# A change to a kernel

A Trainium2 kernel in raw Bass. Each change is traced through the code before it is run; then its result is given, and at the end why.

## The inputs

From the reference program:

~~~python
D_MODEL = 1024
BATCH = 1
SEQ = 128
DEPTH = 2
DEC_BATCH = 1
DEC_SEQ = 256
PAST_LEN = 128
GRID_W = 64
POS_BASE = 10000.0
N_MIXERS = 2
N_LAYERS_A = (DEPTH + 1) // 2
N_LAYERS_B = DEPTH // 2
N_DIR = 2
CHUNK = 64
HA = 8
DKA = 128
DVA = 128
CONV_K = 3
HB = 8
DKB = 128
DVB = 128
N_EXPERTS = 16
N_GROUPS = 4
EXP_PER_GROUP = N_EXPERTS // N_GROUPS
TOP_K = 2
D_FF = 512
EPS = 1e-6
PA = 2 * HA * DKA + 2 * HA * DVA + 2 * N_DIR * HA
CONV_CH = 2 * HA * DKA + HA * DVA
PB = 2 * HB * DKB + 2 * HB * DVB + 2 * N_DIR * HB
kernel_name = "bidir_gdn_mlstm_prefix_diffusion_step"
~~~

The reference program's inputs, by name, type and shape:

~~~text
x_prompt: float32 [1, 128, 1024]
x_sample: float32 [1, 256, 1024]
state_gdn_S: float32 [1, 1, 2, 8, 128, 128]
state_mlstm_C: float32 [1, 1, 2, 8, 128, 128]
state_mlstm_n: float32 [1, 1, 2, 8, 128]
state_mlstm_m: float32 [1, 1, 2, 8]
c: float32 [1, 1024]
c_ctx: float32 [1024]
ada_w: float32 [2, 1024, 6144]
ada_b: float32 [2, 6144]
norm1_g: float32 [2, 1024]
norm2_g: float32 [2, 1024]
gdn_w_in: float32 [1, 1024, 4128]
gdn_conv_w: float32 [1, 3, 3072]
gdn_a_log: float32 [1, 2, 8]
gdn_dt_bias: float32 [1, 2, 8]
gdn_norm_g: float32 [1, 128]
gdn_w_out: float32 [1, 1024, 1024]
mlstm_w_in: float32 [1, 1024, 4128]
mlstm_gate_b: float32 [1, 2, 2, 8]
mlstm_norm_g: float32 [1, 128]
mlstm_w_out: float32 [1, 1024, 1024]
router_w: float32 [1024, 16]
router_bias: float32 [16]
exp_w_gate: float32 [2, 16, 1024, 512]
exp_w_up: float32 [2, 16, 1024, 512]
exp_w_down: float32 [2, 16, 512, 1024]
final_norm_g: float32 [1024]
~~~

## The kernel

This version passes the check below. Parts that the changes do not touch are left out, as marked.

~~~python
from contextlib import ExitStack
import concourse.bass as bass
import numpy as np
from concourse import mybir
F32 = mybir.dt.float32
I32 = mybir.dt.int32
U32 = mybir.dt.uint32
ALU = mybir.AluOpType
ACT = mybir.ActivationFunctionType
AX_X = mybir.AxisListType.X
P = 128
D = 1024
KD = D // P
T_PROMPT = 128
T_SAMPLE = 256
T = T_PROMPT + T_SAMPLE
NT = T // P
DEPTH = 2
H = 8
N_DIR = 2
# ... lines 21 to 27 left out
FF = 512
# ... lines 29 to 32 left out
LEVELS = 6
SLOT = 4096
ADA_BLOCKS = DEPTH * 6 * D // 512
# ... lines 36 to 39 left out
C_ID = 0
# ... lines 41 to 57 left out
    same = (j // CHUNK) == (i // CHUNK)
    for d in range(N_DIR):
        before = (j <= i) if d == 0 else (j >= i)
        c[:, C_INCL + d * P:C_INCL + (d + 1) * P] = same & before
        for lev in range(LEVELS):
# ... lines 63 to 92 left out
    def __init__(self, eng, sem, base=0, turn=None, per=0):
        self.eng, self.sem, self.base, self.turn, self.per, self.n = eng, sem, base, turn, per, 0
# ... lines 95 to 100 left out
def wait_turn(eng, sem, value, held, held_value):
    if not isinstance(value, int):
        value = eng.snap(eng.to_reg(value))
    eng.wait_ge(held, held_value)
    eng.wait_ge(sem, value)
def program(nc, a):
    with ExitStack() as ctx:
        def sb(name, shape, dt=F32):
            return ctx.enter_context(nc.sbuf_tensor(name, shape, dt))
        def sem(name):
            return ctx.enter_context(nc.semaphore(name))
        def dram(name, shape, dt=F32):
            return nc.dram_tensor(name, shape, dt, kind="Internal").ap()
        bank = ctx.enter_context(nc.psum_tensor("bank", [P, 8, 512], F32))
        slot = sb("slot", [P, 6, SLOT])
        const = sb("const", [P, C_ALL])
        xT = sb("xT", [P, KD, T])
        hnT = sb("hnT", [P, KD, T])
        yT = sb("yT", [P, KD, T])
        mod = sb("mod", [P, DEPTH, 6, KD, 2])
        gain = sb("gain", [P, 2 * DEPTH, KD, 2])
        norm_g = sb("norm_g", [P, 2 * DEPTH + 1, KD])
# ... lines 123 to 128 stand in the diff
        router = sb("router", [P, KD, E])
        router_b = sb("router_b", [P, E])
# ... lines 131 to 137 stand in the diff
            lo = at[0]
            at[0] += n
            assert at[0] <= SCR, at[0]
            return scr[:, lo:lo + n]
        def units(x):
# ... lines 143 to 148 stand in the diff
        gate_z = take(T)
        square = take(2 * T).rearrange("p (s t) -> p s t", s=2)
# ... lines 151 to 160 left out
        Dm = slot[:, 5, 0:NU * P]
        DT = slot[:, 5, NU * P:2 * NU * P]
        X = slot[:, 5, 2 * NU * P:3 * NU * P]
        nwT = slot[:, 5, 3 * NU * P:4 * NU * P]
        kbT = slot[:, 5, 4 * NU * P:5 * NU * P]
        LT = slot[:, 1, 0:NU * P]
        qnT = slot[:, 1, NU * P:NU * P + T]
# ... lines 168 to 174 stand in the diff
        hn_d = [dram(f"hn_d{i}", [T, D]) for i in range(DEPTH)]
        list_d = [dram(f"list_d{i}", [N_PASSES * P, 2]) for i in range(DEPTH)]
        out_d = [dram(f"out_d{i}", [2 * T, D]) for i in range(DEPTH)]
        ident = const[:, C_ID:C_ID + P]
        ones = const[:, C_ONES:C_ONES + P]
        eps_col = const[:, C_EPS:C_EPS + 1]
        incl = const[:, C_INCL:C_INCL + N_DIR * P].rearrange("p (d i) -> p d i", d=N_DIR)
        def level_mask(lev):
# ... lines 183 to 196 stand in the diff
        hn_scaled = sem("hn_scaled")
        hn_ready = sem("hn_ready")
# ... lines 199 to 201 left out
        rows_out = sem("rows_out")
        cols_mm = sem("cols_mm")
        cols_ready = sem("cols_ready")
        wout_in = sem("wout_in")
        delta_mm = sem("delta_mm")
# ... lines 207 to 212 stand in the diff
                nc.scalar.activation(yT[:, k, :], xT[:, k, :], ACT.Square).then_inc(sq_ready, 1)
            act.wait_ge(ss_ready, n + 1)
# ... lines 215 to 218 left out
            if n < 2 * DEPTH:
                layer, sub = n // 2, n % 2
                for k in range(KD):
                    act.wait_ge(hn_scaled, 2 * (n * KD + k + 1))
                    for g, lo, hi in SPANS:
                        nc.scalar.activation(hnT[:, k, lo:hi], hnT[:, k, lo:hi], ACT.Identity,
                                             bias=mod[:, layer, 3 * sub, k, g:g + 1]).then_inc(hn_ready, 1)
# ... lines 226 to 238 left out
        def residual_dve(dve, n):
            layer, sub = n // 2, n % 2
            for c in range(KD):
                dve.wait_ge(delta_mm, n * KD + c + 1)
                for g, lo, hi in SPANS:
                    nc.vector.scalar_tensor_tensor(
                        out=xT[:, c, lo:hi], in0=bank[:, c, lo:hi], scalar=mod[:, layer, 3 * sub + 2, c, g:g + 1],
                        in1=xT[:, c, lo:hi], op0=ALU.mult, op1=ALU.add).then_inc(moved, 1)
# ... lines 247 to 278 left out
        def gdn_gates_act(act):
# ... lines 280 to 284 left out
            nc.scalar.activation(W[2], W[1], ACT.Ln, bias=ones[0:R, 0:1]).then_inc(gate_act, 1)
            nc.scalar.activation(row_bias[:, 4:5], row_bias[:, 0:1], ACT.Exp).then_inc(gate_act, 1)
            nc.scalar.activation(W[3], bank[0:R, 1, 0:T], ACT.Exp, scale=-1.0).then_inc(gate_act, 1)
# ... lines 288 to 291 left out
            nc.scalar.activation(cols.rearrange("p q t r -> p (q t r)")[:, 0:4 * NT * R],
                                 bank[:, 2, 0:4 * NT * R], ACT.Copy).then_inc(cols_ready, 1)
        def gdn_gates_dve(dve, step):
            dve.wait_ge(gate_mm, 1)
            nc.vector.tensor_scalar(W[0], bank[0:R, 0, 0:T], row_bias[:, 1:2], None, ALU.add).then_inc(gate_dve, 1)
# ... lines 297 to 310 left out
        def mlstm_gates_act(act):
# ... lines 312 to 316 left out
            nc.scalar.activation(W[3], W[2], ACT.Ln, bias=ones[0:R, 0:1]).then_inc(gate_act, 1)
# ... lines 318 to 322 left out
            nc.scalar.activation(cols.rearrange("p q t r -> p (q t r)")[:, 0:2 * NT * R],
                                 bank[:, 2, 0:2 * NT * R], ACT.Copy).then_inc(cols_ready, 1)
        A0, G0 = 7, 3
        def mlstm_gates_dve(dve, step):
            dve.wait_ge(gate_mm, 2)
            step(nc.vector.tensor_scalar(W[0], bank[0:R, 0, 0:T], row_bias[:, 2:3], None, ALU.add))
            nc.vector.tensor_scalar(W[1], bank[0:R, 1, 0:T], row_bias[:, 3:4], None, ALU.add).then_inc(gate_dve, 1)
# ... lines 330 to 366 left out
        g_w = sem("g_w")
# ... lines 368 to 397 left out
        g_ssb = sem("g_ssb")
        g_o = sem("g_o")
# ... lines 400 to 405 stand in the diff
            kind, d, _ = CHAINS[ch]
            if kind == "s":
# ... lines 408 to 421 left out
        def gdn_pe(pe):
# ... lines 423 to 428 stand in the diff
                    mm.then_inc(g_proj, 1)
# ... lines 430 to 433 left out
                for t in range(NT):
                    mm = nc.tensor.transpose(bank[:, 4, t * P:(t + 1) * P], qkv[:, 2, t * P:(t + 1) * P], ident)
                mm.then_inc(g_tr, 1)
                pe.wait_ge(g_qk, h * 2 + 2)
# ... lines 438 to 443 stand in the diff
                    mm = nc.tensor.matmul(bank[:, 6 + u // NT, t * P:(t + 1) * P], knT[:, t * P:(t + 1) * P],
                                          kbT[:, u * P:(u + 1) * P], start=True, stop=True)
                mm.then_inc(g_kk, 1)
                for t in range(NT):
# ... lines 448 to 453 stand in the diff
                    for t in range(NT):
                        u = g * NT + t
                        mm = nc.tensor.transpose(bank[:, 4 + g, t * P:(t + 1) * P], DT[:, u * P:(u + 1) * P], ident)
                    mm.then_inc(g_ips, 1)
                for lev in range(1, LEVELS):
                    pe.wait_ge(g_lev, h * 5 + lev)
                    for g in range(N_DIR):
                        pe.wait_ge(g_inv, h * 14 + 2 * lev + g + 1)
# ... lines 462 to 466 left out
                    for g in range(N_DIR):
                        pe.wait_ge(g_x, h * 10 + 2 * (lev - 1) + g + 1)
                        for t in range(NT):
                            us = slice((g * NT + t) * P, (g * NT + t + 1) * P)
                            if lev < LEVELS - 1:
                                nc.tensor.matmul(bank[:, 4 + g, t * P:(t + 1) * P], DT[:, us], X[:, us],
                                                 start=True, stop=True)
# ... lines 474 to 479 stand in the diff
                        us = slice((g * NT + t) * P, (g * NT + t + 1) * P)
# ... lines 481 to 493 left out
                for j in range(4):
                    now = [x for x in STEPS if x[1] == j]
                    for ch, _, v, _ in now:
# ... lines 497 to 500 left out
                        if j > 0:
                            pe.wait_ge(g_ssb, h * 10 + STATE_AT[(ch, j - 1)] + 1)
# ... lines 503 to 518 left out
                    for ch, _, v, s in now:
# ... lines 520 to 525 left out
                        if j % 2 == 1:
# ... lines 527 to 536 stand in the diff
                    act.wait_ge(g_proj, h * 4 + s + 1)
                    nc.scalar.activation(qkv[:, s, :], bank[:, s, 0:T], ACT.Identity,
                                         scale=conv_w[:, bass.ds(h, 1), 1, s]).then_inc(g_mid, 1)
# ... lines 540 to 552 left out
                act.wait_ge(cols_ready, 1)
                nc.scalar.activation(hcol[:, :, :].rearrange("p q (d t) -> p q t d", d=N_DIR),
                                     cols[:, :, :, :].rearrange("p q t (d h) -> p q t d h", h=H)[:, :, :, :, bass.ds(h, 1)]
                                     .rearrange("p q t d h -> p q t (d h)"), ACT.Copy).then_inc(g_col, 1)
# ... lines 557 to 560 left out
                for g in range(N_DIR):
                    act.wait_ge(g_ips, h * 22 + g + 1)
                    nc.scalar.activation(Dm[:, g * T:(g + 1) * T], bank[:, 4 + g, 0:T], ACT.Copy).then_inc(g_inv, 1)
                for lev in range(1, LEVELS):
# ... lines 565 to 570 stand in the diff
                                         scale=-1.0).then_inc(g_w2, 1)
                for ch, j, v, _ in STEPS:
# ... lines 573 to 576 left out
                    nc.scalar.activation(vnew[r:r + CHUNK, u * P:(u + 1) * P], bank[r:r + CHUNK, CHAIN_BANK[ch], 0:P],
                                         ACT.Copy).then_inc(g_vsb, 1)
                act.wait_ge(g_o, h * 2 + 1)
                nc.scalar.activation(square[:, 0, :], bank[:, 2, 0:T], ACT.Square).then_inc(g_ors, 1)
                act.wait_ge(g_o, h * 2 + 2)
                nc.scalar.activation(rs[:, 0, :], bank[:, 3, 0:T], ACT.Ln, bias=eps_col,
                                     scale=1.0 / P).then_inc(g_ors, 1)
                act.wait_ge(g_ors, h * 3 + 2)
                nc.scalar.activation(rs[:, 0, :], rs[:, 0, :], ACT.Exp, scale=-0.5).then_inc(g_ors, 1)
        def gdn_dve(dve):
            with dve.Fori(0, H) as h:
# ... lines 588 to 616 left out
                for g in range(N_DIR):
                    v3 = DT[:, g * T:(g + 1) * T].rearrange("p (t i) -> p t i", t=NT)
                    nc.vector.scalar_tensor_tensor(out=v3, in0=v3, scalar=-1.0,
                                                   in1=ident.unsqueeze(1).to_broadcast([P, NT, P]),
                                                   op0=ALU.mult, op1=ALU.add).then_inc(g_inv, 1)
# ... lines 622 to 633 left out
                nc.vector.tensor_tensor(dirs(AT), bank[:, 2, 0:T].unsqueeze(1).to_broadcast([P, N_DIR, T]), dirs(EM),
                                        ALU.mult).then_inc(g_at, 1)
                for lev in range(1, LEVELS):
                    for g in range(N_DIR):
                        gs = slice(g * T, (g + 1) * T)
                        dve.wait_ge(g_ips, h * 22 + 2 + 4 * (lev - 1) + 2 + g + 1)
                        if lev < LEVELS - 1:
# ... lines 641 to 646 stand in the diff
                    kind, d, cs = CHAINS[ch]
# ... lines 648 to 653 left out
                    if old is None:
                        nc.vector.tensor_copy(new, src).then_inc(g_ssb, 1)
                    else:
                        if j == 0:
                            dve.wait_ge(g_state, h * 16 + 16)
                        else:
                            dve.wait_ge(g_ssb, h * 10 + STATE_AT[(ch, j - 1)] + 1)
                        nc.vector.scalar_tensor_tensor(out=new, in0=old, scalar=decay_b[:, end:end + 1], in1=src,
                                                       op0=ALU.mult, op1=ALU.add).then_inc(g_ssb, 1)
# ... lines 663 to 673 stand in the diff
            with pool.Fori(0, H) as h:
                pool.wait_ge(g_col, h * 2 + 2)
                em4 = EM.rearrange("p (d t i) -> p d t i", d=N_DIR, t=NT)
                nc.gpsimd.tensor_tensor(em4, rows_b[:, 0, :, :].rearrange("p d (t i) -> p d t i", t=NT),
                                        hcol[:, 0, :].rearrange("p (d t o) -> p d t o", d=N_DIR, o=1)
                                        .to_broadcast([P, N_DIR, NT, P]), ALU.subtract).then_inc(g_arg, 1)
# ... lines 680 to 682 left out
                nc.gpsimd.tensor_tensor(em4, em4, incl.rearrange("p d (o i) -> p d o i", o=1)
                                        .to_broadcast([P, N_DIR, NT, P]), ALU.mult).then_inc(g_em, 1)
                pool.wait_ge(g_lt, h + 1)
                for lev in range(1, LEVELS):
                    nc.gpsimd.tensor_tensor(
                        levT[:, lev - 1, :].rearrange("p (d t i) -> p d t i", d=N_DIR, t=NT),
                        LT.rearrange("p (d t i) -> p d t i", d=N_DIR, t=NT),
                        level_mask(lev).to_broadcast([P, N_DIR, NT, P]), ALU.mult).then_inc(g_lev, 1)
                nc.gpsimd.tensor_tensor(dirs(qdT), qnT.unsqueeze(1).to_broadcast([P, N_DIR, T]), dirs(decay_b),
                                        ALU.mult).then_inc(g_qd, 1)
# ... lines 693 to 698 stand in the diff
                    sp.dma_start(rows_b[:, q, :, :], src.to_broadcast([P, N_DIR, T])).then_inc(g_rows, 16)
                src = a["gdn_S"].rearrange("(d h) k v -> h k d v", d=N_DIR)[bass.ds(h, 1)]
                sp.dma_start(Ss[:, :, 0, :], src.rearrange("a k d v -> (a k) d v")).then_inc(g_state, 16)
            def store(h):
# ... lines 703 to 719 stand in the diff
        def wout_pe(pe, layer):
            pe.wait_ge(wout_in, 16 * (layer + 1))
            w = slot[:, 2:4, :].rearrange("p s n -> p (s n)").rearrange("p (h n) -> p h n", h=H)
            for c in range(KD):
                for h in range(H):
                    mm = nc.tensor.matmul(bank[:, c, 0:T], w[:, h, c * P:(c + 1) * P], yT[:, h, :],
                                          start=(h == 0), stop=(h == H - 1))
# ... lines 727 to 755 left out
        at[0] = 0
# ... lines 757 to 861 left out
        def mlstm_dve(dve):
            with dve.Fori(0, H) as h:
# ... lines 864 to 875 left out
                for ch, j, s in MCH:
# ... lines 877 to 887 left out
                    else:
                        if j > 0:
                            dve.wait_ge(m_ssb, h * 10 + STATE_AT[(ch, j - 1)] + 1)
                        nc.vector.scalar_tensor_tensor(out=new, in0=old[:, 0:A1], scalar=mrows[:, 1, d, end:end + 1],
                                                       in1=src, op0=ALU.mult, op1=ALU.add).then_inc(m_ssb, 1)
# ... lines 893 to 900 left out
                nc.vector.tensor_tensor(hs, hd[:, 0:T], hd[:, T:2 * T], ALU.add).then_inc(m_h, 1)
# ... lines 902 to 911 left out
        def mlstm_pool(pool):
            with pool.Fori(0, H) as h:
# ... lines 914 to 923 left out
                nc.gpsimd.tensor_tensor(em4, em4, incl.rearrange("p d (o i) -> p d o i", o=1)
                                        .to_broadcast([P, N_DIR, NT, P]), ALU.mult).then_inc(m_em, 1)
# ... lines 926 to 928 left out
        def mlstm_sync(sp):
            def weights(h):
                sp.dma_start(slot[:, 0, :], a["mlstm_w"][bass.ds(h, 1), :, :].rearrange("a p n -> p (a n)")).then_inc(m_w, 16)
            def rows_and_states(h):
                for q in range(3):
                    src = rows_d[1, q].rearrange("(d h) t -> h d t", d=N_DIR)[bass.ds(h, 1), :, :]
                    sp.dma_start(mrows[:, q, :, :], src.to_broadcast([P, N_DIR, T])).then_inc(m_rows, 16)
                src = a["mlstm_C"].rearrange("(d h) k v -> h k d v", d=N_DIR)[bass.ds(h, 1)]
                sp.dma_start(Cs[:, :, 0, 0:A1], src.rearrange("a k d v -> (a k) d v")).then_inc(m_state, 16)
            def store(h):
                wait_turn(sp, m_ssb, h * 10 + 10, rows_out, 80)
# ... lines 940 to 942 left out
            sp.wait_ge(rows_out, 80)
            rows_and_states(0)
            with sp.Fori(0, H - 1) as h:
                wait_turn(sp, m_proj, h * 4 + 4, rows_out, 80)
                weights(h + 1)
                store(h)
                wait_turn(sp, m_h, h + 1, rows_out, 80)
                rows_and_states(h + 1)
            store(H - 1)
        at[0] = 0
        htok = take(2 * D).rearrange("p (s n) -> p s n", s=2)
        XG = take(2 * D).rearrange("p (s n) -> p s n", s=2)
        xgT = take(D)
        sl = take(FF)
        hid = take(FF)
        hidT = take(FF)
        ysb = take(D)
# ... lines 960 to 991 left out
        e_listed = [sem(f"e_listed{i}") for i in range(DEPTH)]
        e_list_in = sem("e_list_in")
        e_lt = sem("e_lt")
        e_expl = sem("e_expl")
# ... lines 996 to 1002 stand in the diff
        w_down = [slot[:, 4, :].rearrange("p (k n) -> p k n", k=KF), slot[:, 3, :].rearrange("p (k n) -> p k n", k=KF)]
# ... lines 1004 to 1039 left out
        def route_act(act, layer):
            for t in range(NT):
# ... lines 1042 to 1044 left out
                for b in range(2):
                    nc.scalar.activation(htok[:, t % 2, b * 512:(b + 1) * 512], bank[:, 2 * (t % 2) + b, :],
                                         ACT.Copy).then_inc(e_tok, 1)
            act.wait_ge(e_shift, layer + 1)
            nc.scalar.activation(rt[0], rt[0], ACT.Exp).then_inc(e_prob, 1)
        def route_dve(dve, layer, step):
# ... lines 1051 to 1098 left out
            TT(rt[6], rt[4], rt[5], ALU.add).then_inc(e_count, 1)
# ... lines 1100 to 1136 left out
            nc.vector.tensor_copy(expl[:, :, 0:N_PASSES], bank[:, 7, 0:2 * N_PASSES].rearrange("p (k n) -> p k n", k=2))\
                .then_inc(e_expl, 1)
# ... lines 1139 to 1145 left out
        def moe_pe(pe, layer, n):
            e = moe[layer]
# ... lines 1148 to 1155 stand in the diff
                        mm = nc.tensor.matmul(bank[:, b, :], xgT[:, k * P:(k + 1) * P], w[:, k, :],
                                              start=(k == 0), stop=(k == KD - 1))
                    mm.then_inc(e["up"], 1)
# ... lines 1159 to 1164 left out
            def down(p, par):
                pe.wait_ge(e["ht"], p + 1)
                pe.wait_ge(e[f"d_in{par}"], loads(p, par, 16))
                for b in range(2):
# ... lines 1169 to 1172 left out
                    mm.then_inc(e["y_ps"], 1)
            def turn_hidden(p):
                pe.wait_ge(e["hid"], p + 1)
                for k in range(KF):
# ... lines 1177 to 1184 stand in the diff
            turn_hidden(0)
            with pe.Fori(1, n - 1, 2) as p:
# ... lines 1187 to 1200 left out
            down(n - 1, 1)
        def moe_act(act, layer, n):
# ... lines 1203 to 1216 stand in the diff
            tokens(0)
            gate(0)
            tokens(1)
            hidden(0)
            with act.Fori(1, n - 1) as p:
# ... lines 1222 to 1228 left out
            out(n - 1)
        def moe_dve(dve, layer, n):
# ... lines 1231 to 1237 stand in the diff
                nc.vector.tensor_tensor(hid, sl, bank[:, 1, :], ALU.mult).then_inc(e["hid"], 1)
# ... lines 1239 to 1245 stand in the diff
            with dve.Fori(1, n - 1) as p:
                product(p)
# ... lines 1248 to 1252 left out
        def moe_start_pool(pool, layer):
            pool.wait_ge(e_place, 2 * layer + 1)
            pool.wait_ge(list_clear, 16 * DEPTH)
# ... lines 1256 to 1262 left out
            pool.wait_ge(e_expl, layer + 1)
            for t in range(NT):
                pool.wait_ge(e_hn_out[t], 16 * (layer + 1))
        def moe_pool(pool, layer, n):
            e = moe[layer]
            def gather(p, par, idx_count):
                nc.gpsimd.tensor_copy(gidx[:, par:par + 1], expl[:, 0, bass.ds(p, 1)]).then_inc(e["idx"], 1)
                wait_turn(pool, e["idx"], idx_count, e_expl, layer + 1)
                nc.gpsimd.indirect_dma_start(XG[:, par, :], None, hn_d[layer],
                                             bass.IndirectOffsetOnAxis(ap=gidx[:, par:par + 1], axis=0),
                                             bounds_check=T - 1, oob_is_err=False).then_inc(e[f"got{par}"], 16)
# ... lines 1274 to 1281 stand in the diff
                pool.sem_inc(e["y_free"], 1)
            pool.sem_inc(e["y_free"], 1)
            gather(0, 0, 1)
            gather(1, 1, 2)
            with pool.Fori(0, n - 2, 2) as p:
                wait_turn(pool, e["xp"], p + 1, e_expl, layer + 1)
                gather(p + 2, 0, p * 2 + 3)
                scatter(p, p * 2 + 4)
                wait_turn(pool, e["xp"], p + 2, e_expl, layer + 1)
# ... lines 1291 to 1294 left out
        def moe_weights(sp, layer):
# ... lines 1296 to 1299 left out
            def gate_up(x, par):
                for dst, name in ((w_gate, "w_g"), (w_up, "w_u")):
                    sp.dma_start(dst[par].rearrange("p k f -> p (k f)"),
                                 a[name][bass.ds(x, 1)].rearrange("a p n -> (a p) n")).then_inc(e[f"gu_in{par}"], 16)
            def down(x, par):
                sp.dma_start(w_down[par].rearrange("p k n -> p (k n)"),
                             a["w_d"][bass.ds(x, 1)].rearrange("a p n -> (a p) n")).then_inc(e[f"d_in{par}"], 16)
# ... lines 1307 to 1312 left out
        def moe_sync(sp, layer, n):
            e, expert, gate_up, down = moe_weights(sp, layer)
            sp.wait_ge(e["up"], 2)
            gate_up(layer * E + 2, 0)
            with sp.Fori(1, n - 3, 2) as p:
                x = [expert(p + i) for i in range(1, 4)]
                wait_turn(sp, e["up"], p * 2 + 2, e_place, 2 * layer + 2)
                gate_up(x[1], 1)
                wait_turn(sp, e["y_ps"], p * 2, e_place, 2 * layer + 2)
                down(x[0], 0)
                wait_turn(sp, e["up"], p * 2 + 4, e_place, 2 * layer + 2)
                gate_up(x[2], 0)
                wait_turn(sp, e["y_ps"], p * 2 + 2, e_place, 2 * layer + 2)
                down(x[1], 1)
            wait_turn(sp, e["up"], n * 2 - 4, e_place, 2 * layer + 2)
            x = [expert(n - 2), expert(n - 1)]
            gate_up(x[1], 1)
            wait_turn(sp, e["y_ps"], n * 2 - 6, e_place, 2 * layer + 2)
            down(x[0], 0)
            wait_turn(sp, e["y_ps"], n * 2 - 4, e_place, 2 * layer + 2)
            down(x[1], 1)
            wait_turn(sp, e["up"], n * 2, e_place, 2 * layer + 2)
            wait_turn(sp, e["y_free"], n + 1, e_place, 2 * layer + 2)
# ... lines 1336 to 1338 left out
        def combine_dve(dve, layer, step):
            dve.wait_ge(e_yk, 32 * (layer + 1))
            for t in range(NT):
                step(nc.vector.tensor_scalar(yk[:, 0, t, :], yk[:, 0, t, :], g_tok_k[0][:, t:t + 1], None, ALU.mult))
                nc.vector.scalar_tensor_tensor(out=yk[:, 0, t, :], in0=yk[:, 1, t, :], scalar=g_tok_k[1][:, t:t + 1],
                                               in1=yk[:, 0, t, :], op0=ALU.mult, op1=ALU.add).then_inc(e_comb, 1)
# ... lines 1345 to 1357 left out
        def _(sp):
            for i in range(6):
                sp.dma_start(slot[:, i, :], a["ada_w"][i]).then_inc(ada_in[i], 16)
                if i == 0:
                    for name, dst in LOADS:
# ... lines 1363 to 1381 stand in the diff
            route_sync(sp, 0)
            lists_sync(sp, 0)
            moe_sync(sp, 0, passes(sp, 0))
            sp.wait_ge(gate_dve, G0 + 2)
            sp.dma_start(rows_d[1, 0], W[11]).then_inc(rows_out, 16)
            sp.wait_ge(gate_act, A0 + 6)
            sp.dma_start(rows_d[1, 1], W[15]).then_inc(rows_out, 16)
            sp.dma_start(rows_d[1, 2], W[16]).then_inc(rows_out, 16)
# ... lines 1390 to 1396 left out
            sp.dma_start(a["o_m"], m_fin[:, 2:3]).then_inc(stored, 16)
            sp.wait_ge(hn_scaled, 2 * KD * (2 * DEPTH + 1))
            sp.dma_start(a["o_y"], hnT[:, :, :]).then_inc(stored, 16)
            sp.wait_ge(stored, 32)
            sp.wait_ge(g_stored, 16 * H)
            sp.wait_ge(m_stored, 16 * H)
# ... lines 1403 to 1426 stand in the diff
                    columns_pe(pe, (W[8], W[17]))
                    pe.wait_ge(cols_ready, 2)
                    mlstm_pe(pe)
                wout_pe(pe, layer)
                pe.wait_ge(moved, moved_after(2 * layer + 1))
                block_norm_pe(pe, 2 * layer + 1)
                route_pe(pe, layer)
# ... lines 1434 to 1441 stand in the diff
        @block.scalar
        def _(act):
            act.wait_ge(const_in, 16 * CONST_DMAS)
# ... lines 1445 to 1456 stand in the diff
            moe_act(act, 1, passes(act, 1))
            block_norm_act(act, 4, moved_after(4))
        @block.vector
# ... lines 1460 to 1483 stand in the diff
            route_dve(dve, 0, step)
# ... lines 1485 to 1501 left out
        def _(pool):
            nc.gpsimd.memset(far_f[:, :], float(FAR)).then_inc(far_out, 1)
# ... lines 1504 to 1509 stand in the diff
            moe_pool(pool, 1, passes(pool, 1))
_OUTS = [("o_y", (P, KD, T)), ("o_S", (N_DIR * H, P, P)), ("o_C", (N_DIR * H, P, P + 1)), ("o_m", (N_DIR * H, 1))]
def laid_out(v):
    f = np.ascontiguousarray
    x = np.concatenate([v["x_prompt"][0], v["x_sample"][0]], 0)
    def heads(w):
        w = w[0][:, :4 * D].reshape(KD, P, 4, H, P)
# ... lines 1517 to 1521 left out
    norms = np.stack([v["norm1_g"][0], v["norm2_g"][0], v["norm1_g"][1], v["norm2_g"][1], v["final_norm_g"]])
# ... lines 1523 to 1563 left out
~~~

## The check

Each version is built for the chip and then run in the instruction-level simulator with its race detector on. The run must end, and the outputs must be finite and agree with the reference within bounds. A version can fail by a data race, a semaphore race, a deadlock, NaN or inf, wrong values, a read of memory that it has not written, or a refusal by the build. The simulator fills memory that was never written with NaN and refuses most reads of bytes that still belong to an earlier tile. The race detector takes semaphore waits and drains, with what follows from them, as order. Queue order serves between TensorE's matmuls and transposes, except in the row-tile case below; on another engine it does not order a compute instruction's write after an earlier compute instruction's read, whatever the distance. It also counts as data races, when nothing orders them, two engines on one PSUM bank and 32-partition quadrant, reads included; two matmuls from different row tiles of one tiling mode into one bank and quadrant; and two Pool instructions in which different Q7 cores both read or both write the same 16 partitions, the cores being counted from each operand's start partition. A wait on an engine's compute instruction covers its earlier compute instructions. Most reads of SBUF or PSUM bytes last written under another tensor's name are refused, padding included.

## Change 1, to the kernel above

~~~diff
--- before.py
+++ after.py
@@ -123,6 +123,7 @@
         ada_b = sb("ada_b", [P, DEPTH * 6 * KD])
         cond = sb("cond", [P, KD, 2])
         rs = sb("rs", [P, 2, T])
+        ada_rows = sb("ada_rows", [34, 2, 512])
         head_g = sb("head_g", [P, DEPTH])
         conv_w = sb("conv_w", [P, H, 3, 3])
         w_gates = sb("w_gates", [P, DEPTH, KD, 2 * N_DIR * H])
@@ -131,7 +132,7 @@
         row_bias = sb("row_bias", [N_DIR * H, 5])
         cols = sb("cols", [P, 4, NT, N_DIR * H])
         hcol = sb("hcol", [P, 4, NU])
-        SCR = 13200
+        SCR = 11520
         scr = sb("scr", [P, SCR])
         at = [0]
         def take(n, where=None):
@@ -143,6 +144,7 @@
             return x.rearrange("p (u i) -> p u i", u=NU)
         def dirs(x):
             return x.rearrange("p (d t) -> p d t", d=N_DIR)
+        WORK_AT = 2 * N_DIR * T
         rows_b = take(2 * N_DIR * T).rearrange("p (q d t) -> p q d t", q=2, d=N_DIR)
         decay_b = take(N_DIR * T)
         qkv = take(3 * T).rearrange("p (s t) -> p s t", s=3)
@@ -168,7 +170,7 @@
         knT = slot[:, 1, NU * P + T:NU * P + 2 * T]
         tmpT = slot[:, 1, NU * P + 2 * T:NU * P + 3 * T]
         R = N_DIR * H
-        work = [slot[0:R, 1 + 3 * (i // 10), (i % 10) * T:(i % 10 + 1) * T] for i in range(20)]
+        work = [scr[0:R, WORK_AT + i * T:WORK_AT + (i + 1) * T] for i in range(20)]
         small = sb("small", [R, 8, NC])
         m_fin = sb("m_fin", [R, 3])
         rows_d = dram("rows_d", [DEPTH, 3, R, T])
@@ -183,14 +185,13 @@
             m = const[:, C_LEV + lev * N_DIR * P:C_LEV + (lev + 1) * N_DIR * P]
             return m.rearrange("p (d o i) -> p d o i", d=N_DIR, o=1)
         const_in = sem("const_in")
-        x_in = sem("x_in")
         dve_step = sem("dve_step")
-        act_step = sem("act_step")
         ada_in = [sem(f"ada_in{i}") for i in range(6)]
+        ada_rows_sb = sem("ada_rows_sb")
+        ada_turned = sem("ada_turned")
         cond_ready = sem("cond_ready")
         ada_used = sem("ada_used")
         mod_ready = sem("mod_ready")
-        x_ready = sem("x_ready")
         sq_ready = sem("sq_ready")
         ss_ready = sem("ss_ready")
         rs_ready = sem("rs_ready")
@@ -207,6 +208,46 @@
         moved = sem("moved")
         stored = sem("stored")
         n_static = {"dve": 0, "act": 0}
+        GROUP = 4
+        mod_blocks = mod.rearrange("p l s (x j) c -> p (l s x) j c", j=4)
+        ada_b_blocks = ada_b[:, :].rearrange("p (b j) -> p b j", j=4)
+        ADA_SLOT = (0, 1, 2, 3, 4, 5, 2, 3)
+        def ada_place(i):
+            return slice(32 * (i % 2), 32 * (i % 2) + 2), i // 2
+        def ada_product(out, w):
+            w = w.rearrange("p (k n) -> p k n", k=KD)
+            for k in range(KD):
+                mm = nc.tensor.matmul(out, cond[:, k, :], w[:, k, :], start=(k == 0), stop=(k == KD - 1))
+            return mm
+        def ada_products_pe(pe, g):
+            for i in range(GROUP):
+                b = g * GROUP + i
+                pe.wait_ge(ada_in[ADA_SLOT[b]], 32 if b >= 6 else 16)
+                ada_product(bank[ada_place(i)[0], 4 + i, :], slot[:, ADA_SLOT[b], :]).then_inc(ada_used, 1)
+        def ada_turn_pe(pe, g):
+            for i in range(GROUP):
+                pe.wait_ge(ada_rows_sb, g * GROUP + i + 1)
+                rows, half = ada_place(i)
+                for j in range(4):
+                    mm = nc.tensor.transpose(bank[:, 3, (i * 4 + j) * 2:(i * 4 + j + 1) * 2],
+                                             ada_rows[rows, half, j * P:(j + 1) * P], ident[rows, rows])
+            mm.then_inc(ada_turned, 1)
+        def ada_group_dve(dve, g):
+            for i in range(GROUP):
+                dve.wait_ge(ada_used, g * GROUP + i + 1)
+                rows, half = ada_place(i)
+                nc.vector.tensor_copy(ada_rows[rows, half, :], bank[rows, 4 + i, :]).then_inc(ada_rows_sb, 1)
+            dve.wait_ge(ada_turned, g + 1)
+            bs = slice(g * GROUP, (g + 1) * GROUP)
+            nc.vector.tensor_tensor(mod_blocks[:, bs], bank[:, 3, 0:GROUP * 8].rearrange("p (b j c) -> p b j c", b=GROUP, j=4),
+                                    ada_b_blocks[:, bs].unsqueeze(3).to_broadcast([P, GROUP, 4, 2]),
+                                    ALU.add).then_inc(mod_ready, 1)
+        def gains_dve(step, norms):
+            for n in norms:
+                layer, sub = n // 2, n % 2
+                step(nc.vector.tensor_scalar(gain[:, n], mod[:, layer, 3 * sub + 1], 1.0, None, ALU.add))
+                step(nc.vector.tensor_tensor(gain[:, n], gain[:, n],
+                                             norm_g[:, n, :].unsqueeze(2).to_broadcast([P, KD, 2]), ALU.mult))
         def block_norm_act(act, n, after):
             act.wait_ge(moved, after)
             for k in range(KD):
@@ -400,6 +441,11 @@
         g_ors = sem("g_ors")
         g_y = sem("g_y")
         g_dve = sem("g_dve")
+        g_ada_in = [sem(f"g_ada_in{i}") for i in range(2)]
+        g_ada = sem("g_ada")
+        g_ada_sb = sem("g_ada_sb")
+        g_ada_tr = sem("g_ada_tr")
+        g_mod = sem("g_mod")
         CHAINS = (("s", 0, (2, 3, 4, 5)), ("s", 1, (5, 4, 3, 2)), ("p", 0, (0, 1)), ("p", 1, (1, 0)))
         CHAIN_BANK = (0, 1, 6, 7)
         def state_of(ch, j):
@@ -423,6 +469,8 @@
             with pe.Fori(0, H) as h:
                 pe.wait_ge(g_w, h * 16 + 16)
                 for s in range(4):
+                    if s == 2:
+                        pe.wait_ge(g_y, h * 2 + 2)
                     for k in range(KD):
                         mm = nc.tensor.matmul(bank[:, s, 0:T], slot[:, 0, (k * 4 + s) * P:(k * 4 + s + 1) * P],
                                               hnT[:, k, :], start=(k == 0), stop=(k == KD - 1))
@@ -438,6 +486,8 @@
                 for t in range(NT):
                     mm = nc.tensor.transpose(bank[:, 5, t * P:(t + 1) * P], knT[:, t * P:(t + 1) * P], ident)
                 mm.then_inc(g_tr, 1)
+                pe.wait_ge(g_ada_in[0], h * 16 + 16)
+                ada_product(bank[ada_place(0)[0], 3, :], slot[:, 2, :]).then_inc(g_ada, 1)
                 pe.wait_ge(g_kb, h + 1)
                 for u in range(NU):
                     t = u % NT
@@ -448,6 +498,8 @@
                     mm = nc.tensor.matmul(bank[:, 2, t * P:(t + 1) * P], knT[:, t * P:(t + 1) * P],
                                           qnT[:, t * P:(t + 1) * P], start=True, stop=True)
                 mm.then_inc(g_kk, 1)
+                pe.wait_ge(g_ada_in[1], h * 16 + 16)
+                ada_product(bank[ada_place(1)[0], 3, :], slot[:, 3, :]).then_inc(g_ada, 1)
                 pe.wait_ge(g_tok, h + 1)
                 for g in range(N_DIR):
                     pe.wait_ge(g_inv, h * 14 + g + 1)
@@ -474,6 +526,14 @@
                             mm = nc.tensor.matmul(bank[:, 6 + g, t * P:(t + 1) * P], X[:, us], DT[:, us],
                                                   start=True, stop=True)
                         mm.then_inc(g_ips, 1)
+                    if lev == LEVELS - 2:
+                        pe.wait_ge(g_ada_sb, h * 2 + 2)
+                        for i in range(2):
+                            rows, half = ada_place(i)
+                            for j in range(4):
+                                mm = nc.tensor.transpose(bank[:, 3, (i * 4 + j) * 2:(i * 4 + j + 1) * 2],
+                                                         ada_rows[rows, half, j * P:(j + 1) * P], ident[rows, rows])
+                        mm.then_inc(g_ada_tr, 1)
                 for g in range(N_DIR):
                     pe.wait_ge(g_inv, h * 14 + 12 + g + 1)
                     for t in range(NT):
@@ -527,10 +587,10 @@
                             mm = into_output(vnew[:, u * P:(u + 1) * P], AT[:, u * P:(u + 1) * P],
                                              (c // 2) * P, (c // 2 + 1) * P)
                 mm.then_inc(g_o, 1)
+                pe.wait_ge(g_mod, h + 1)
                 pe.wait_ge(g_ors, h * 3 + 1)
                 nc.tensor.matmul(bank[:, 3, 0:T], ones, square[:, 0, :], start=True, stop=True).then_inc(g_o, 1)
-                pe.wait_ge(g_ors, h * 3 + 2)
-                pe.wait_ge(g_y, h * 2 + 2)
+                pe.wait_ge(g_ssb, h * 10 + 10)
         def gdn_act(act):
             with act.Fori(0, H) as h:
                 for s in range(3):
@@ -565,6 +625,10 @@
                     for g in range(N_DIR):
                         act.wait_ge(g_ips, h * 22 + 2 + 4 * (lev - 1) + g + 1)
                         nc.scalar.activation(X[:, g * T:(g + 1) * T], bank[:, g, 0:T], ACT.Copy).then_inc(g_x, 1)
+                    if lev in (1, 2):
+                        rows, half = ada_place(lev - 1)
+                        act.wait_ge(g_ada, h * 2 + 2)
+                        nc.scalar.activation(ada_rows[rows, half, :], bank[rows, 3, :], ACT.Copy).then_inc(g_ada_sb, 1)
                 for g in range(N_DIR):
                     act.wait_ge(g_wps, h * 2 + g + 1)
                     nc.scalar.activation(nwT[:, g * T:(g + 1) * T], bank[:, 4 + g, 0:T], ACT.Copy,
@@ -641,6 +705,11 @@
                             nc.vector.tensor_tensor(Dm[:, gs], Dm[:, gs], bank[:, 4 + g, 0:T], ALU.subtract)
                         nc.vector.tensor_tensor(DT[:, gs], DT[:, gs], bank[:, 6 + g, 0:T],
                                                 ALU.subtract).then_inc(g_inv, 1)
+                dve.wait_ge(g_ada_tr, h + 1)
+                bs = bass.ds(h * 2 + 2 * GROUP, 2)
+                nc.vector.tensor_tensor(mod_blocks[:, bs], bank[:, 3, 0:16].rearrange("p (b j c) -> p b j c", b=2, j=4),
+                                        ada_b_blocks[:, bs].unsqueeze(3).to_broadcast([P, 2, 4, 2]),
+                                        ALU.add).then_inc(g_mod, 1)
                 for ch, j, _, s in STEPS:
                     if s is None:
                         continue
@@ -663,11 +732,11 @@
                 dve.wait_ge(g_ors, h * 3 + 3)
                 nc.vector.scalar_tensor_tensor(out=tmpT, in0=bank[:, 2, 0:T], scalar=head_g[:, 0:1], in1=rs[:, 0, :],
                                                op0=ALU.mult, op1=ALU.mult).then_inc(g_y, 1)
-                dve.wait_ge(g_y, h * 2 + 1)
+                dve.wait_ge(g_y, h * 2 + 3)
                 nc.vector.tensor_tensor(yT[:, bass.ds(h, 1), :].rearrange("p a t -> p (a t)"), tmpT, gate_z,
                                         ALU.mult).then_inc(g_y, 1)
                 dve.wait_ge(g_stored, h * 16 + 16)
-                dve.wait_ge(g_y, h * 2 + 2)
+                dve.wait_ge(g_y, h * 2 + 4)
                 assert step.n == GDN_DVE
         g_stored = sem("g_stored")
         def gdn_pool(pool):
@@ -693,6 +762,9 @@
         def gdn_sync(sp):
             def weights(h):
                 sp.dma_start(slot[:, 0, :], a["gdn_w"][bass.ds(h, 1), :, :].rearrange("a p n -> p (a n)")).then_inc(g_w, 16)
+            def modulations(b, i):
+                sp.dma_start(slot[:, 2 + i, :], a["ada_w"][bass.ds(b, 1)].rearrange("a p n -> (a p) n"))\
+                    .then_inc(g_ada_in[i], 16)
             def rows_and_states(h):
                 for q in range(2):
                     src = rows_d[0, q].rearrange("(d h) t -> h d t", d=N_DIR)[bass.ds(h, 1), :, :]
@@ -703,17 +775,24 @@
                 wait_turn(sp, g_ssb, h * 10 + 10, rows_out, 32)
                 dst = a["o_S"].rearrange("(d h) k v -> h k d v", d=N_DIR)[bass.ds(h, 1)]
                 sp.dma_start(dst.rearrange("a k d v -> (a k) d v"), Sp[:, :, 1, :]).then_inc(g_stored, 16)
-            weights(0)
             sp.wait_ge(rows_out, 32)
             rows_and_states(0)
+            for i in range(2):
+                sp.wait_ge(ada_used, 7 + i)
+                modulations(2 * GROUP + i, i)
             with sp.Fori(0, H - 1) as h:
                 wait_turn(sp, g_proj, h * 4 + 4, rows_out, 32)
                 weights(h + 1)
+                for i in range(2):
+                    wait_turn(sp, g_ada, h * 2 + 1 + i, rows_out, 32)
+                    modulations(h * 2 + 2 * GROUP + 2 + i, i)
                 store(h)
                 wait_turn(sp, g_o, h * 2 + 1, rows_out, 32)
                 wait_turn(sp, g_em, h + 1, rows_out, 32)
                 wait_turn(sp, g_kb, h + 1, rows_out, 32)
                 rows_and_states(h + 1)
+            sp.wait_ge(g_ada, 2 * H)
+            wout_sync(sp, 0)
             store(H - 1)
         def wout_sync(sp, layer):
             sp.dma_start(slot[:, 2:4, :], a["w_out"][layer].rearrange("p (s n) -> p s n", s=2)).then_inc(wout_in, 16)
@@ -996,7 +1075,7 @@
         e_yk = sem("e_yk")
         e_comb = sem("e_comb")
         PASS = ("gu_in0", "gu_in1", "d_in0", "d_in1", "got0", "got1", "put", "idx", "xp",
-                "xga", "xgd", "up", "silu", "hid", "ht_ps", "ht", "y_ps", "ya", "yd", "y_free")
+                "xg", "up", "silu", "hid", "ht_ps", "ht", "y_ps", "y_sb", "y_free")
         moe = [{name: sem(f"e{layer}_{name}") for name in PASS} for layer in range(DEPTH)]
         w_gate = [slot[:, 0, :].rearrange("p (k f) -> p k f", k=KD), slot[:, 5, :].rearrange("p (k f) -> p k f", k=KD)]
         w_up = [slot[:, 1, :].rearrange("p (k f) -> p k f", k=KD), slot[:, 2, :].rearrange("p (k f) -> p k f", k=KD)]
@@ -1148,8 +1227,7 @@
             def loads(q, par, each):
                 return (q + 1 if par else q + 2) * (each // 2)
             def gate_up(p, par):
-                pe.wait_ge(e["xga"], p + 1)
-                pe.wait_ge(e["xgd"], p + 1)
+                pe.wait_ge(e["xg"], 2 * p + 2)
                 pe.wait_ge(e[f"gu_in{par}"], loads(p, par, 32))
                 for b, w in ((0, w_gate[par]), (1, w_up[par])):
                     for k in range(KD):
@@ -1177,8 +1255,7 @@
                     mm = nc.tensor.transpose(bank[:, 4, k * P:(k + 1) * P], hid[:, k * P:(k + 1) * P], ident)
                 mm.then_inc(e["ht_ps"], 1)
             def outputs_taken(p):
-                pe.wait_ge(e["ya"], p + 1)
-                pe.wait_ge(e["yd"], p + 1)
+                pe.wait_ge(e["y_sb"], 2 * p + 2)
             turn_tokens(0, 0)
             gate_up(0, 0)
             turn_tokens(1, 1)
@@ -1203,14 +1280,14 @@
             e = moe[layer]
             def tokens(p):
                 act.wait_ge(e["xp"], p + 1)
-                nc.scalar.activation(xgT[:, 0:512], bank[:, 2, :], ACT.Copy).then_inc(e["xga"], 1)
+                nc.scalar.activation(xgT[:, 0:512], bank[:, 2, :], ACT.Copy).then_inc(e["xg"], 1)
             def gate(p):
                 act.wait_ge(e["up"], 2 * p + 1)
                 nc.scalar.activation(sl, bank[:, 0, :], ACT.Silu).then_inc(e["silu"], 1)
             def out(p):
                 act.wait_ge(e["y_ps"], 2 * p + 1)
                 act.wait_ge(e["y_free"], p + 1)
-                nc.scalar.activation(ysb[:, 0:512], bank[:, 5, :], ACT.Copy).then_inc(e["ya"], 1)
+                nc.scalar.activation(ysb[:, 0:512], bank[:, 5, :], ACT.Copy).then_inc(e["y_sb"], 1)
             def hidden(p):
                 act.wait_ge(e["ht_ps"], p + 1)
                 nc.scalar.activation(hidT, bank[:, 4, :], ACT.Copy).then_inc(e["ht"], 1)
@@ -1231,7 +1308,7 @@
             e = moe[layer]
             def tokens(p):
                 dve.wait_ge(e["xp"], p + 1)
-                nc.vector.tensor_copy(xgT[:, 512:1024], bank[:, 3, :]).then_inc(e["xgd"], 1)
+                nc.vector.tensor_copy(xgT[:, 512:1024], bank[:, 3, :]).then_inc(e["xg"], 1)
             def product(p):
                 dve.wait_ge(e["up"], 2 * p + 2)
                 dve.wait_ge(e["silu"], p + 1)
@@ -1239,7 +1316,7 @@
             def out(p):
                 dve.wait_ge(e["y_ps"], 2 * p + 2)
                 dve.wait_ge(e["y_free"], p + 1)
-                nc.vector.tensor_copy(ysb[:, 512:1024], bank[:, 6, :]).then_inc(e["yd"], 1)
+                nc.vector.tensor_copy(ysb[:, 512:1024], bank[:, 6, :]).then_inc(e["y_sb"], 1)
             tokens(0)
             product(0)
             tokens(1)
@@ -1274,8 +1351,7 @@
             def scatter(p, idx_count):
                 nc.gpsimd.tensor_copy(sidx[:, :], expl[:, 1, bass.ds(p, 1)]).then_inc(e["idx"], 1)
                 wait_turn(pool, e["idx"], idx_count, e_expl, layer + 1)
-                wait_turn(pool, e["ya"], p + 1, e_expl, layer + 1)
-                wait_turn(pool, e["yd"], p + 1, e_expl, layer + 1)
+                wait_turn(pool, e["y_sb"], p * 2 + 2, e_expl, layer + 1)
                 nc.gpsimd.indirect_dma_start(out_d[layer], bass.IndirectOffsetOnAxis(ap=sidx[:, 0:1], axis=0),
                                              ysb, None, bounds_check=2 * T - 1, oob_is_err=False).then_inc(e["put"], 16)
                 wait_turn(pool, e["put"], p * 16 + 16, e_expl, layer + 1)
@@ -1363,19 +1439,17 @@
                         sp.dma_start(dst, a[name]).then_inc(const_in, 16)
                     sp.dma_start(router_b[:, :], a["router_b"].to_broadcast([P, E])).then_inc(const_in, 16)
                     sp.dma_start(m_fin[:, 1:2], a["mlstm_m"]).then_inc(const_in, 16)
-            with sp.Fori(0, ADA_BLOCKS // 6 - 1) as b:
-                for i in range(6):
-                    wait_turn(sp, ada_used, b * 6 + i + 1, ada_used, 1)
-                    sp.dma_start(slot[:, i, :], a["ada_w"][bass.ds(b * 6 + 6 + i, 1)].rearrange("a p n -> (a p) n"))\
-                        .then_inc(ada_in[i], 16)
-            sp.wait_ge(ada_used, ADA_BLOCKS)
+            sp.wait_ge(ada_used, 1)
+            sp.dma_start(slot[:, 0, :], a["gdn_w"][0]).then_inc(g_w, 16)
+            for b in (6, 7):
+                sp.wait_ge(ada_used, ADA_SLOT[b] + 1)
+                sp.dma_start(slot[:, ADA_SLOT[b], :], a["ada_w"][b]).then_inc(ada_in[ADA_SLOT[b]], 16)
             sp.wait_ge(far_out, 1)
             for layer in range(DEPTH):
                 sp.dma_start(list_d[layer].rearrange("(p n) k -> p (n k)", p=P), far_f[:, :]).then_inc(list_clear, 16)
             sp.wait_ge(gate_dve, 2)
             sp.dma_start(rows_d[0, 0], W[7]).then_inc(rows_out, 16)
             sp.dma_start(rows_d[0, 1], W[8]).then_inc(rows_out, 16)
-            wout_sync(sp, 0)
             gdn_sync(sp)
             sp.wait_ge(delta_mm, KD)
             moe_first_sync(sp, 0)
@@ -1403,24 +1477,18 @@
         @block.tensor
         def _(pe):
             pe.wait_ge(cond_ready, 1)
-            with pe.Fori(0, ADA_BLOCKS // 6) as b:
-                for i in range(6):
-                    pe.wait_ge(ada_in[i], b * 16 + 16)
-                    w = slot[:, i, :].rearrange("p (k n) -> p k n", k=KD)
-                    for j in range(4):
-                        for k in range(KD):
-                            mm = nc.tensor.matmul(bank[:, 0, bass.ds(b * 48 + (i * 4 + j) * 2, 2)],
-                                                  w[:, k, j * P:(j + 1) * P], cond[:, k, :],
-                                                  start=(k == 0), stop=(k == KD - 1))
-                    mm.then_inc(ada_used, 1)
-            pe.wait_ge(mod_ready, 1)
+            ada_products_pe(pe, 0)
+            ada_turn_pe(pe, 0)
             for layer in range(DEPTH):
                 block_norm_pe(pe, 2 * layer)
                 gates_pe(pe, layer)
                 if layer == 0:
+                    ada_products_pe(pe, 1)
                     pe.wait_ge(gate_dve, 3)
                     columns_pe(pe, (W[7], W[8], W[12], W[11]))
                     pe.wait_ge(cols_ready, 1)
+                    ada_turn_pe(pe, 1)
+                    pe.wait_ge(mod_ready, 2)
                     gdn_pe(pe)
                 else:
                     pe.wait_ge(gate_act, A0 + 6)
@@ -1434,8 +1502,7 @@
                 n = passes(pe, layer)
                 pe.wait_ge(e_expl, layer + 1)
                 moe_pe(pe, layer, n)
-                pe.wait_ge(moe[layer]["ya"], n)
-                pe.wait_ge(moe[layer]["yd"], n)
+                pe.wait_ge(moe[layer]["y_sb"], n * 2)
                 combine_pe(pe, layer)
                 pe.wait_ge(moved, moved_after(2 * layer + 2))
             block_norm_pe(pe, 2 * DEPTH)
@@ -1445,12 +1512,14 @@
             nc.scalar.activation(cond[:, :, :], cond[:, :, :], ACT.Silu).then_inc(cond_ready, 1)
             block_norm_act(act, 0, MOVED_X)
             gdn_gates_act(act)
+            act.wait_ge(rows_out, 32)
             gdn_act(act)
             block_norm_act(act, 1, moved_after(1))
             route_act(act, 0)
             moe_act(act, 0, passes(act, 0))
             block_norm_act(act, 2, moved_after(2))
             mlstm_gates_act(act)
+            act.wait_ge(rows_out, 80)
             mlstm_act(act)
             block_norm_act(act, 3, moved_after(3))
             route_act(act, 1)
@@ -1460,24 +1529,20 @@
         def _(dve):
             step = Chain(dve, dve_step)
             dve.wait_ge(const_in, 16 * CONST_DMAS)
-            nc.vector.memset(m_fin[:, 0:1], 0.0)
+            nc.vector.memset(m_fin[:, 0:1], 0.0).then_inc(g_y, 2)
             nc.vector.tensor_tensor(xT[:, :, T_PROMPT:T], xT[:, :, T_PROMPT:T], hnT[:, :, 0:T_SAMPLE],
                                     ALU.add).then_inc(moved, 1)
-            dve.wait_ge(ada_used, ADA_BLOCKS)
-            n_mod = DEPTH * 6 * KD
-            nc.vector.tensor_tensor(mod.rearrange("p l s k c -> p (l s k) c"),
-                                    bank[:, 0, 0:2 * n_mod].rearrange("p (n c) -> p n c", c=2),
-                                    ada_b[:, :].unsqueeze(2).to_broadcast([P, n_mod, 2]), ALU.add).then_inc(mod_ready, 1)
+            ada_group_dve(dve, 0)
             dve.wait_ge(mod_ready, 1)
             dve.wait_ge(moved, 1)
-            for n in range(2 * DEPTH):
-                layer, sub = n // 2, n % 2
-                step(nc.vector.tensor_scalar(gain[:, n], mod[:, layer, 3 * sub + 1], 1.0, None, ALU.add))
-                step(nc.vector.tensor_tensor(gain[:, n], gain[:, n],
-                                             norm_g[:, n, :].unsqueeze(2).to_broadcast([P, KD, 2]), ALU.mult))
+            gains_dve(step, (0,))
             block_norm_dve(dve, 0)
             gdn_gates_dve(dve, step)
+            ada_group_dve(dve, 1)
+            dve.wait_ge(mod_ready, 2)
             gdn_dve(dve)
+            dve.wait_ge(g_mod, H)
+            gains_dve(step, range(1, 2 * DEPTH))
             residual_dve(dve, 0)
             dve.wait_ge(moved, moved_after(1))
             block_norm_dve(dve, 1)
@@ -1504,6 +1569,8 @@
             gdn_pool(pool)
             moe_start_pool(pool, 0)
             moe_pool(pool, 0, passes(pool, 0))
+            pool.wait_ge(cols_ready, 2)
+            pool.wait_ge(rows_out, 80)
             nc.gpsimd.memset(v_aug[:, :, P:VA], 1.0).then_inc(m_ones, 1)
             mlstm_pool(pool)
             moe_start_pool(pool, 1)
~~~

### Trace

1. Hunks in order.
- `ada_rows` [34, 2, 512] is added; SCR goes 13200 to 11520.
- WORK_AT = 1536; `work` moves from slots 1 and 4 into `scr`.
- Semaphores: x_in, act_step and x_ready go; ada_rows_sb and ada_turned come.
- ADA helpers: products into banks 4..7, transposes into bank 3, `mod_blocks`, `gains_dve`.
- g_ada_in, g_ada, g_ada_sb, g_ada_tr and g_mod are added.
- gdn_pe: g_y wait at s == 2, two ADA products and eight transposes in bank 3, g_mod wait, tail wait now g_ssb.
- gdn_act: two copies to `ada_rows`. gdn_dve: `mod` addition, g_y targets raised by 2.
- gdn_sync: `modulations` into slots 2 and 3, `wout_sync` moved to the end.
- MoE: xga/xgd become xg, ya/yd become y_sb.
- Main blocks: first loads, group calls, rows_out waits, memset incrementing g_y by 2, Pool waits before v_aug.

2. Space. `ada_rows` costs 1024 floats, 4096 B per partition; `scr` gives back 1680 floats, 6720 B. The total falls. Work tiles run from 1536 to 1536 + 20*384 = 9216, inside 11520. `take` asserts its own bound, and some of its calls are left out.

3. Do the work rows collide with their new neighbours? rows_b holds 0..1536, so its loads miss W. decay_b, qkv and the later tiles up to AT overlap W, and the DMAs of W[7] and W[8] must finish first. `act.wait_ge(rows_out, 32)` precedes gdn_act; Pool's EM write waits g_col, which ACT increments after that wait. PE's column reads precede `pe.wait_ge(cols_ready, 1)` and gdn_pe. In layer 1 ACT waits rows_out 80, and Pool waits cols_ready 2 and rows_out 80 before v_aug. Closed for the printed accesses.

4. ADA loads. Blocks 0..5 sit in slots 0..5. gdn_w goes to slot 0 after ada_used 1; blocks 6 and 7 go to slots 2 and 3 after ada_used 3 and 4, and their products wait for 32. Blocks 8 and 9 reload slots 2 and 3 after ada_used 7 and 8. In the loop h = 0 loads 10 and 11, h = 3 loads 16 and 17, h = 6 loads 22 and 23, each after g_ada 2h+1+i. All 24 blocks arrive. w_out goes to slots 2:4 after g_ada 16. Closed.

5. Products of group 0: `ada_product(bank[ada_place(i)[0], 4 + i, :], ...)`. i=0 writes bank 4 partitions 0:2, i=1 bank 5 partitions 32:34, i=2 bank 6 partitions 0:2, i=3 bank 7 partitions 32:34. Inputs use all 128 partitions, so only column tiles change, and each output has its own bank. DVE copies row i after ada_used i+1. `ada_rows` is written under its own name on exactly the rows the transposes read. Legal.

6. Transposes of group 0:
`mm = nc.tensor.transpose(bank[:, 3, (i * 4 + j) * 2:(i * 4 + j + 1) * 2], ada_rows[rows, half, j * P:(j + 1) * P], ident[rows, rows])`.
For i=0 the contraction rows are partitions 0:2 and the output is bank 3, all 128 partitions, columns 0..8. For i=1 they are partitions 32:34 and the output is bank 3, all 128 partitions, columns 8..16. i=2 returns to 0:2 with columns 16..24, i=3 to 32:34 with columns 24..32.
The Trainium skill's TensorE page takes the row tile from the start partition of the SBUF operands, in strips of 32. Two contraction rows fit one strip, so i=0 is row tile 0 and i=1 is row tile 32, with the same shape and therefore one tiling mode. They write the same bank and all four quadrants.

7. Does anything order those two row tiles? Between them stands `pe.wait_ge(ada_rows_sb, g * GROUP + i + 1)`. For i=1 the value 2 comes from DVE's second copy, which waited only `dve.wait_ge(ada_used, 2)`, a product. Nothing in that chain waits for the i=0 transposes: `mm.then_inc(ada_turned, 1)` sits after the loop, on the last transpose only. Queue order does not serve across row tiles of one tiling mode in one bank and quadrant. The skill's PSUM page says that different row tiles may not access one bank at once, and that writes from two of them collide or give wrong sums. Disjoint columns do not help. This is an unordered pair.

8. The same pattern inside gdn_pe: after `pe.wait_ge(g_ada_sb, h * 2 + 2)` the loop over i in 0, 1 issues four transposes from rows 0:2 and four from 32:34 into bank 3, columns 0..8 and 8..16, with no wait at all between. Every head h = 0..7 repeats it. The finding of step 7 stands without its loading delays.

9. Bank 3 otherwise. DVE reads group 0 after ada_turned 1. Group 1 transposes wait ada_rows_sb 5, which DVE signals after that read. Group 1's read increments mod_ready to 2, waited before gdn_pe. In the head, the square matmul waits g_mod h+1. block_norm_pe(0) no longer follows a mod_ready wait; its bank is in left-out lines, so no claim is made.

10. g_y counts. The memset supplies 2, so PE passes s == 2 at h=0; DVE's first product makes 3 and the second 4, matching waits 2h+3 and 2h+4. At h=1 PE waits 4, at h=7 it waits 16. Banks 0 and 1 are protected by g_ssb 10h+10 at the head's end, banks 2 and 3 by g_y. gate_z is rewritten after the s=3 projection, itself after g_y. Closed.

11. xg with two producers. At p=0 PE needs 2. Each of ACT and DVE gives one, and neither can reach tokens(1), because its xp increment follows gate_up(0), which waited for both. y_sb: out(p+1) needs y_free p+2, given after scatter p, which waited y_sb 2p+2. No engine can substitute its later increment for the other's. Closed.

12. Weighing. Buffers, counts and the merged semaphores hold where printed. The certain fault is transposes from row tiles 0 and 32 into the same quadrants of bank 3 with no completion wait, first in ada_turn_pe(0), ahead of any head. It is independent of data, since the order is missing on every schedule. The remaining doubt is how the builder assigns a tile to a two-row operand. The forecast is a data race reported on PSUM bank 3.

Verdict before the run: it fails with a data race (chance of passing: 23 in 100).

### Result

The version failed with a data race.

~~~text
PsumBankConflict: PSUM bank conflict (core 0): PE WRITE(bank) and the earlier PE WRITE(bank) both use PSUM bank 3, partitions 0-31, and nothing orders them: the earlier instruction is PE instruction #36 and engine PE is only synchronized with PE instructions through #16. PSUM collision: two Tensor Engine matmuls from different row tiles (stationary operands at SBUF partitions 0 and 32, tiling mode 32x128) write the same PSUM bank quadrant (partitions 0-127 and 0-127) without ordering. The PE array runs different row tiles of one tiling mode concurrently; on trn2 this is NRT error 1004 (PSUM_COLLISION) at 4 or more fp32 columns per matmul and silently wrong sums at 1-2 columns.
Prior Instruction I-730 :  PE Matmult out=[dt.float32@bank_set+1542:[[4096, 128], [1, 2]]] in=[dt.float32@const_set:[[2989, 2], [1, 2]], dt.float32@ada_rows_set+384:[[1024, 2], [1, 128]]] start_tensor_calc=True stop_tensor_calc=True is_transpose=True tile_size=(32, 128) tile_position=(0, 0) 
Current Instruction I-732 :  PE Matmult wait:S[ada_rows_sb]>=2 out=[dt.float32@bank_set+1544:[[4096, 128], [1, 2]]] in=[dt.float32@const_set+95680:[[2989, 2], [1, 2]], dt.float32@ada_rows_set+32768:[[1024, 2], [1, 128]]] start_tensor_calc=True stop_tensor_calc=True is_transpose=True tile_size=(32, 128) tile_position=(32, 0) 
~~~

## Trying a fix

Step 7 found it. I-730 (column 1542, instruction #36) is i=0, j=3; I-732 (1544) is i=1, j=0. `ada_rows_sb` 2 reaches PE only through #16, the second product. Step 8's loop needs the same cure: a completion wait between row tiles.

~~~diff
--- before.py
+++ after.py
@@ -228,9 +228,10 @@
             for i in range(GROUP):
                 pe.wait_ge(ada_rows_sb, g * GROUP + i + 1)
+                pe.wait_ge(ada_turned, g * GROUP + i)
                 rows, half = ada_place(i)
                 for j in range(4):
                     mm = nc.tensor.transpose(bank[:, 3, (i * 4 + j) * 2:(i * 4 + j + 1) * 2],
                                              ada_rows[rows, half, j * P:(j + 1) * P], ident[rows, rows])
-            mm.then_inc(ada_turned, 1)
+                mm.then_inc(ada_turned, 1)
         def ada_group_dve(dve, g):
             for i in range(GROUP):
@@ -238,5 +239,5 @@
                 rows, half = ada_place(i)
                 nc.vector.tensor_copy(ada_rows[rows, half, :], bank[rows, 4 + i, :]).then_inc(ada_rows_sb, 1)
-            dve.wait_ge(ada_turned, g + 1)
+            dve.wait_ge(ada_turned, (g + 1) * GROUP)
             bs = slice(g * GROUP, (g + 1) * GROUP)
             nc.vector.tensor_tensor(mod_blocks[:, bs], bank[:, 3, 0:GROUP * 8].rearrange("p (b j c) -> p b j c", b=GROUP, j=4),
@@ -530,9 +531,10 @@
                         pe.wait_ge(g_ada_sb, h * 2 + 2)
                         for i in range(2):
+                            pe.wait_ge(g_ada_tr, h * 2 + i)
                             rows, half = ada_place(i)
                             for j in range(4):
                                 mm = nc.tensor.transpose(bank[:, 3, (i * 4 + j) * 2:(i * 4 + j + 1) * 2],
                                                          ada_rows[rows, half, j * P:(j + 1) * P], ident[rows, rows])
-                        mm.then_inc(g_ada_tr, 1)
+                            mm.then_inc(g_ada_tr, 1)
                 for g in range(N_DIR):
                     pe.wait_ge(g_inv, h * 14 + 12 + g + 1)
@@ -706,5 +708,5 @@
                         nc.vector.tensor_tensor(DT[:, gs], DT[:, gs], bank[:, 6 + g, 0:T],
                                                 ALU.subtract).then_inc(g_inv, 1)
-                dve.wait_ge(g_ada_tr, h + 1)
+                dve.wait_ge(g_ada_tr, h * 2 + 2)
                 bs = bass.ds(h * 2 + 2 * GROUP, 2)
                 nc.vector.tensor_tensor(mod_blocks[:, bs], bank[:, 3, 0:16].rearrange("p (b j c) -> p b j c", b=2, j=4),
~~~

Each row tile's last transpose now increments, and PE waits for it before the next row tile writes bank 3. DVE waits for 4 and 8 on `ada_turned` and for 2h + 2 on `g_ada_tr`, so every transpose is counted. Later increments follow DVE's read through `ada_rows_sb` or `g_mod`. No space is added. The remaining risk is a hidden fault: the bank of `block_norm_pe(0)` and the reader of the z projection in bank 3 stand in left-out lines. Chance of passing: 72 in 100.

The patched version failed with a data race.

~~~text
RaceCondition: Single-core race (core 0)
WRITE(yT) without proper synchronization with prior op READ(yT) which is PE instruction #1884, but this WRITE is only synchronized with PE instructions through #1876.
Prior Instruction I-1271 :  PE Matmult out=[dt.float32@bank_set:[[4096, 128], [1, 384]]] in=[dt.float32@yT_set+2688:[[3072, 128], [1, 384]], dt.float32@slot_set+15360:[[24576, 128], [1, 128]]] start_tensor_calc=False stop_tensor_calc=True tile_size=(128, 128) tile_position=(0, 0)  update:S[delta_mm]++1
Current Instruction I-3244 : DVE TensorTensor out=[dt.float32@yT_set:R[DVE_tmp_3249][[3072, 128], [1, 384]]] in=[dt.float32@slot_set+5632:[[24576, 128], [1, 384]], dt.float32@scr_set+3456:[[11520, 128], [1, 384]]] op=AluOpType.mult  update:S[g_y]++1
~~~

### A second try, on top of the first

The run shows that the bank 3 fault is gone; a fault that it hid now shows. The prior read, PE #1884 (I-1271), is `wout_pe`'s last matmul for c=0: `yT` offset 2688 = 7 * 384 is h=7, and it increments `delta_mm`. The current write, I-3244, is `gdn_dve`'s product into `yT`, synchronized only through #1876, the instruction before that eight-matmul group. The order should be the reverse: write, then read. Change 1 replaced the head's last wait, `pe.wait_ge(g_y, h * 2 + 2)`, by `g_ssb` and moved the `g_y` wait to s == 2 of the following head. After h=7 no head follows, so `wout_pe` waits only `wout_in`. One wait after the loop restores the order: the memset's 2 plus two increments per head make 2 * H + 2.

~~~diff
--- before.py
+++ after.py
@@ -594,4 +594,5 @@
                 nc.tensor.matmul(bank[:, 3, 0:T], ones, square[:, 0, :], start=True, stop=True).then_inc(g_o, 1)
                 pe.wait_ge(g_ssb, h * 10 + 10)
+            pe.wait_ge(g_y, 2 * H + 2)
         def gdn_act(act):
             with act.Fori(0, H) as h:
~~~

At 18 both products of head 7 are complete, and the wait covers DVE's earlier heads, so `wout_pe` reads a finished `yT`. DVE's last read of bank 2 and, through `g_ors`, ACT's read of bank 3 then also precede the output products. No cycle arises: those products need only `g_o` 16, which PE gives before the wait. The remaining risk lies in layer 1, where the work rows in `scr` meet left-out mLSTM tiles. Chance of passing: 77 in 100.

The patched version passed the check.

The run confirms that the patched version passes the check; it was not run on a chip. Both faults are cured. The hidden fault did not lie in the left-out lines that the first try named: the tail of `gdn_pe` and the reads of `wout_pe` are printed. It gives up concurrent transposes in row tiles 0 and 32, and any start of `wout_pe` before DVE has finished head 7's product into `yT`. The new waits for i=0 add no order, since their counts are already implied. The waits inside `gdn_pe` were not tested alone, so that hunk is not proven by itself.

## Why change 1 failed

The message, the check's text and the Trainium skill's PSUM page give the rule: row tiles of one mode may not write one bank and quadrant unordered. Before the change, 128-partition products filled the modulations, so no second row tile took part in them. For `yT`, a wait must cover the last write; the old tail wait on `g_y` did. A chip would be exposed to both: for 1 or 2 fp32 columns the message gives silently wrong sums, and `wout_pe` could read head 7 of `yT` before DVE has written it.

The trace in hindsight. Steps 6 and 7 decided the first fault, and step 8 rightly named its second site.

Step 10 is false in "banks 2 and 3 by g_y ... Closed": that holds only between heads. After h=7 the tail waits only `g_ssb`. Besides the reported `yT` race, `wout_pe` could write bank 2 unordered with the DVE product that reads it, and bank 3 unordered with ACT's `Ln` that reads it. The patched version's wait after the loop covers all three. Step 12's "Buffers, counts and the merged semaphores hold where printed" is false for the same reason, since `yT` and banks 2 and 3 are unguarded there in printed lines.

Step 12's doubt about tile assignment is settled: tile_size=(32, 128), positions (0, 0) and (32, 0). Step 9 left `block_norm_pe(0)` open on left-out lines; the passing run reported nothing there.

To carry over. When small matmul or transpose operands of one tiling mode are staged at different 32-partition offsets, check that their outputs do not share a PSUM bank and quadrant without a completion wait or an explicit drain between them. When a loop's tail wait is moved to the next iteration's start, check what guards the code after the last iteration.
